# Mixer tail: convolution and attention output projections, sub-layer norm overlapped with the end of attention, small subtractions moved from GpSimd to VectorE

A Trainium2 kernel in Tile, reviewed for correctness before it was run.

## The reference

~~~python
import math
import jax, jax.numpy as jnp
from jax import lax
import numpy as np
D_MODEL = 1024
BATCH = 1
SEQ = 1024
DEPTH = 1
CHUNK = 64
Q_BLOCK = 128
CONV_WIDTH = D_MODEL // 2
CONV_K = 3
DA_HEADS = 4
DA_HEAD_DIM = 64
DA_V_DIM = 2 * DA_HEAD_DIM
DA_QK_WIDTH = 2 * DA_HEADS * DA_HEAD_DIM
DA_V_WIDTH = DA_HEADS * DA_V_DIM
D_FF = 2816
ROPE_THETA = 10000.0
NORM_EPS = 1e-6
LAMBDA_STD = 0.1
IN_SPLITS = [CONV_WIDTH, CONV_WIDTH, CONV_WIDTH, DA_QK_WIDTH, DA_QK_WIDTH, DA_V_WIDTH, D_MODEL, D_MODEL]
IN_WIDTH = sum(IN_SPLITS)
kernel_name = "hybrid_conv_diffattn_macaron_block"
def rms_norm(x, g):
    xf = x.astype(jnp.float32)
    y = xf * lax.rsqrt(jnp.mean(xf * xf, axis=-1, keepdims=True) + NORM_EPS)
    return (y * g.astype(jnp.float32)).astype(x.dtype)
def swiglu(x, w_gate, w_up, w_down):
    return (jax.nn.silu(x @ w_gate) * (x @ w_up)) @ w_down
def rope_tables(seq, dim):
    inv_freq = 1.0 / (ROPE_THETA ** (jnp.arange(0, dim, 2, dtype=jnp.float32) / dim))
    ang = jnp.arange(seq, dtype=jnp.float32)[:, None] * inv_freq[None, :]
    return jnp.cos(ang)[:, None, :], jnp.sin(ang)[:, None, :]
def apply_rope(x, cos, sin):
    xf = x.astype(jnp.float32)
    x1, x2 = jnp.split(xf, 2, axis=-1)
    out = jnp.concatenate([x1 * cos - x2 * sin, x2 * cos + x1 * sin], axis=-1)
    return out.astype(x.dtype)
def short_gated_conv(xc, b_gate, c_gate, conv_w):
    z = c_gate * xc
    rhs = conv_w[:, None, :].astype(z.dtype)
    zc = lax.conv_general_dilated(z, rhs, window_strides=(1,), padding=[(CONV_K - 1, 0)],
                                  dimension_numbers=('NWC', 'WIO', 'NWC'),
                                  feature_group_count=z.shape[-1])
    return b_gate * zc
def diff_attention(q, k, v, lam):
    bsz, seq = q.shape[0], q.shape[1]
    nb = seq // Q_BLOCK
    scale = 1.0 / math.sqrt(DA_HEAD_DIM)
    k_chunk = jnp.arange(seq) // CHUNK
    qb = q.reshape(bsz, nb, Q_BLOCK, 2 * DA_HEADS, DA_HEAD_DIM).transpose(1, 0, 2, 3, 4)
    def block(args):
        q_blk, blk_idx = args
        s = jnp.einsum('bqhd,bkhd->bhqk', q_blk, k).astype(jnp.float32) * scale
        q_chunk = (blk_idx * Q_BLOCK + jnp.arange(Q_BLOCK)) // CHUNK
        mask = k_chunk[None, :] <= q_chunk[:, None]
        s = jnp.where(mask[None, None], s, -jnp.inf)
        p = jax.nn.softmax(s, axis=-1).reshape(bsz, DA_HEADS, 2, Q_BLOCK, seq)
        a = p[:, :, 0] - lam * p[:, :, 1]
        return jnp.einsum('bhqk,bkhe->bqhe', a.astype(v.dtype), v)
    o = lax.map(block, (qb, jnp.arange(nb)))
    return o.transpose(1, 0, 2, 3, 4).reshape(bsz, seq, DA_HEADS, DA_V_DIM)
def setup_inputs(seed: int = 0) -> dict:
    key = jax.random.key(seed)
    ks = jax.random.split(key, 24)
    f32 = jnp.float32
    def w(k, shape, fan_in):
        return jax.random.normal(k, shape, f32) * (fan_in ** -0.5)
    def gain(k, shape):
        return 1.0 + 0.02 * jax.random.normal(k, shape, f32)
    L = DEPTH
    return {
        "x": jax.random.normal(ks[0], (BATCH, SEQ, D_MODEL), f32),
        "norm_ffn1": gain(ks[1], (L, D_MODEL)),
        "ffn1_gate": w(ks[2], (L, D_MODEL, D_FF), D_MODEL),
        "ffn1_up": w(ks[3], (L, D_MODEL, D_FF), D_MODEL),
        "ffn1_down": w(ks[4], (L, D_FF, D_MODEL), D_FF),
        "norm_mix": gain(ks[5], (L, D_MODEL)),
        "w_in": w(ks[6], (L, D_MODEL, IN_WIDTH), D_MODEL),
        "b_gate": 0.01 * jax.random.normal(ks[7], (L, 2 * D_MODEL), f32),
        "conv_w": w(ks[8], (L, CONV_K, CONV_WIDTH), CONV_K),
        "w_conv_out": w(ks[9], (L, CONV_WIDTH, D_MODEL), CONV_WIDTH),
        "lambda_q1": LAMBDA_STD * jax.random.normal(ks[10], (L, DA_HEAD_DIM), f32),
        "lambda_k1": LAMBDA_STD * jax.random.normal(ks[11], (L, DA_HEAD_DIM), f32),
        "lambda_q2": LAMBDA_STD * jax.random.normal(ks[12], (L, DA_HEAD_DIM), f32),
        "lambda_k2": LAMBDA_STD * jax.random.normal(ks[13], (L, DA_HEAD_DIM), f32),
        "subln_g": gain(ks[14], (L, DA_V_DIM)),
        "w_attn_out": w(ks[15], (L, DA_V_WIDTH, D_MODEL), DA_V_WIDTH),
        "w_o": w(ks[16], (L, D_MODEL, D_MODEL), D_MODEL),
        "norm_ffn2": gain(ks[17], (L, D_MODEL)),
        "ffn2_gate": w(ks[18], (L, D_MODEL, D_FF), D_MODEL),
        "ffn2_up": w(ks[19], (L, D_MODEL, D_FF), D_MODEL),
        "ffn2_down": w(ks[20], (L, D_FF, D_MODEL), D_FF),
        "norm_final": gain(ks[21], (D_MODEL,)),
    }
def reference(x, norm_ffn1, ffn1_gate, ffn1_up, ffn1_down, norm_mix, w_in, b_gate, conv_w,
              w_conv_out, lambda_q1, lambda_k1, lambda_q2, lambda_k2, subln_g, w_attn_out, w_o,
              norm_ffn2, ffn2_gate, ffn2_up, ffn2_down, norm_final):
    bsz, seq, _ = x.shape
    cos, sin = rope_tables(seq, DA_HEAD_DIM)
    split_pts = list(np.cumsum(IN_SPLITS)[:-1])
    h = x
    for l in range(DEPTH):
        h = h + 0.5 * swiglu(rms_norm(h, norm_ffn1[l]), ffn1_gate[l], ffn1_up[l], ffn1_down[l])
        u = rms_norm(h, norm_mix[l])
        proj = u @ w_in[l]
        xc, bg, cg, q, k, v, g_conv, g_attn = jnp.split(proj, split_pts, axis=-1)
        y_conv = short_gated_conv(xc, bg, cg, conv_w[l]) @ w_conv_out[l]
        q = apply_rope(q.reshape(bsz, seq, 2 * DA_HEADS, DA_HEAD_DIM), cos, sin)
        k = apply_rope(k.reshape(bsz, seq, 2 * DA_HEADS, DA_HEAD_DIM), cos, sin)
        v = v.reshape(bsz, seq, DA_HEADS, DA_V_DIM)
        lambda_init = 0.8 - 0.6 * math.exp(-0.3 * l)
        lam = (jnp.exp(jnp.sum(lambda_q1[l].astype(jnp.float32) * lambda_k1[l].astype(jnp.float32)))
               - jnp.exp(jnp.sum(lambda_q2[l].astype(jnp.float32) * lambda_k2[l].astype(jnp.float32)))
               + lambda_init)
        o = diff_attention(q, k, v, lam)
        o = rms_norm(o, subln_g[l]) * (1.0 - lambda_init)
        y_attn = o.reshape(bsz, seq, DA_V_WIDTH) @ w_attn_out[l]
        g_conv = jax.nn.sigmoid(g_conv + b_gate[l, :D_MODEL])
        g_attn = jax.nn.sigmoid(g_attn + b_gate[l, D_MODEL:])
        h = h + (g_conv * y_conv + g_attn * y_attn) @ w_o[l]
        h = h + 0.5 * swiglu(rms_norm(h, norm_ffn2[l]), ffn2_gate[l], ffn2_up[l], ffn2_down[l])
    return rms_norm(h, norm_final)
_drawn_inputs = setup_inputs
def setup_inputs(seed=0):
    import zlib
    import numpy as np
    out = dict(_drawn_inputs(seed))
    spreads = {}
    factors = {'norm_ffn1': 4.77,
     'b_gate': 26.346,
     'lambda_q1': 200.0,
     'subln_g': 41.768,
     'norm_ffn2': 21.657,
     'norm_final': 20.915,
     'lambda_q2': 43.28,
     'lambda_k2': 8.0}
    for name, (base, spread) in spreads.items():
        noise = np.random.default_rng([zlib.crc32(name.encode()), seed]).standard_normal(out[name].shape)
        drawn = base * np.exp(spread * noise) if base else spread * noise
        out[name] = __import__('jax').numpy.asarray(drawn.astype(out[name].dtype))
    for name, factor in factors.items():
        out[name] = (out[name] * factor).astype(out[name].dtype)
    return out
~~~

## The kernel before

This version passed the check below.

Parts that the change does not touch are left out, as marked.

~~~python
import math
from collections import deque
from contextlib import ExitStack
import numpy as np
import concourse.bass as bass
import concourse.tile as tile
from concourse import mybir
from concourse._compat import with_exitstack
from concourse.masks import make_identity
F32 = mybir.dt.float32
F32R = mybir.dt.float32r
AF = mybir.ActivationFunctionType
ALU = mybir.AluOpType
AX = mybir.AxisListType
P = 128
SEQ = 1024
TH = 512
D = 1024
DFF = 2816
NFP = DFF // 256
NWP = 20
EPS = 1e-6
HEADS = 4
LAM_INIT = 0.8 - 0.6 * math.exp(-0.3 * 0)
NEG_BIG = -1.5e38
C_G1, C_GM, C_G2, C_GF = 0, 8, 16, 24
C_BG = 32
C_CW = 48
C_SUB = 60
C_N = 61
ORDER = (2, 1, 7, 6, 4, 5, 3)
A_STEPS = {7: (((0, 0), (0, 0), (1, 0), -1),), 6: (((0, 0), (1, 1), (0, 0), -1),), 5: (((1, 0), (1, 0), (1, 1), 1),)}
A_POST = {6: (((0, 1), (0, 1), (0, 0), -1),)}
A_USE = {1: (0, 0), 2: (0, 1), 3: (0, 1), 4: (1, 1), 5: (1, 0), 6: (0, 0), 7: (0, 0)}
B_STEPS = {7: (((0, 1), (1, 1), (0, 1), -1),), 6: (((0, 0), (0, 1), (0, 0), 1),),
           4: (((1, 0), (1, 0), (0, 0), -1),), 5: (((0, 0), (1, 1), (0, 0), -1),)}
B_USE = {1: (0, 0), 2: (1, 0), 3: (1, 1), 4: (1, 0), 5: (0, 0), 6: (0, 0), 7: (0, 1), 9: (0, 1)}
CHAIN = {2: "z", 1: "x", 7: "w", 6: "x", 4: "w", 5: "x", 3: "x"}
HEADS_OF = (2, 1, 7)
TAKES = {2: (0, 0), 1: (0, 0), 7: (1, 1), 6: (1, 0), 4: (1, 0), 5: (1, 1), 3: (0, 1)}
LAST = {(0, 0): 1, (1, 0): 4, (1, 1): 5, (0, 1): 3}
A_FIRST = {2: (0, 1), 1: (0, 0), 7: (1, 0), 6: (1, 1)}
C_FIRST = {2: (0, 0), 7: (1, 1), 6: (1, 0), 3: (0, 1)}
PLAIN = {(0, 0): 1, (1, 0): 2, (0, 1): 9, (1, 1): 3}
# ... lines 45 to 93 left out
class Stream(Operands):
    def __init__(self, k, src, chunks):
        super().__init__(k)
        self.src, self.chunks = src, chunks
        self.raw = {}
    def load(self, x):
        i, c = x
        j0, j1 = self.chunks[c]
# ... lines 102 to 114 left out
class K:
    BUFS = {"Q": 19, "A": 4, "F": 4, "C": 10}
    AHEAD = 4
    BG = 4
    HP = 400
    def __init__(self, ctx, tc, io):
# ... lines 121 to 124 left out
        ep = lambda **kw: ctx.enter_context(tc.tile_pool(**kw))
# ... lines 126 to 134 left out
    def t(self, tag, shape, dtype=F32, bufs=None):
        self.n += 1
        return self.sb.tile(shape, dtype, tag=tag, name=f"{tag}_{self.n}", bufs=bufs or self.BUFS.get(tag, 1))
    def C(self, dtype=F32):
        return self.t("C", [P, TH], dtype)
    PS_BUFS = {"ps": 1, "sc": 2, "ot": 1, "at": 2}
    def ps(self, tag="ps"):
        self.n += 1
        w = SEQ if tag == "sc" else TH
        return self.psum.tile([P, w], F32, tag=tag, name=f"{tag}_{self.n}", bufs=self.PS_BUFS[tag])
    def psd(self):
        kind = ("sc", "at", "sc", "ps", "half", "ot", "half", "at")[self.rot % 8]
        self.rot += 1
# ... lines 148 to 154 left out
    def dt(self, name, shape):
        return self.dram.tile(shape, F32, tag=name, name=name)
# ... lines 157 to 167 left out
    def background(self, n=None):
        for _ in range(min(len(self.bg), n or self.BG)):
            self.bg.popleft()()
    def share(self, key, frac):
        a = self.acc.get(key, 0.0) + frac
        hit = a >= 1.0 - 1e-9
        self.acc[key] = a - 1.0 if hit else a
        return hit
    def tt(self, out, a, b, op, pool=0.0, key="tt"):
        e = self.nc.gpsimd if self.share(key, pool) else self.nc.vector
        e.tensor_tensor(out, a, b, op)
    def split(self, src, hi, lo, hi_act=1.0, lo_pool=0.0, key="s"):
        if self.share(key + "h", hi_act):
            self.nc.scalar.copy(hi, src)
# ... lines 182 to 187 left out
    def make_a(self, i, get, nk):
# ... lines 189 to 191 left out
        return o
    def mm3(self, ps, a, b, nk, first=True):
        hi, lo = b
        mm = lambda *x, **kw: self.nc.tensor.matmul(*x, skip_group_check=True, **kw)
        for k in range(nk):
            mm(ps, a[:, 0, k], hi[:, k], start=first and k == 0, stop=False)
            mm(ps, a[:, 0, k], lo[:, k], start=False, stop=False)
            mm(ps, a[:, 1, k], hi[:, k], start=False, stop=k == nk - 1)
    def load_raw(self, src):
        r = self.t("Q", [P, 2, 8, P])
        self.nc.sync.dma_start(r, src)
        return r
    def pair_jobs(self, raw, B, done, single=None):
        nc = self.nc
        C, bank = {}, {}
# ... lines 207 to 235 left out
    def plain_jobs(self, raws, B, dones):
        made, acc = {}, {}
        def job(x, o, t, n, kk):
# ... lines 239 to 259 left out
            return prep, run
        return [job(x, o, t, n, kk) for t in range(2) for n, kk in enumerate((t, 1 - t)) for x in range(len(raws)) for o in range(2)]
    def two(self, a, b):
        return [x for ab in zip(a, b) for x in ab]
    def res(self, nks, W, B, key, h, scale, done, ahead=None, pre=None):
        nc = self.nc
        bank = {}
        steps = [(i, c) for i in ORDER for c in range(len(nks))]
        end = len(nks) - 1
        def job(m, i, c, j):
            nk = nks[c]
            get = lambda o, k: W(o, k, c)[:, :nk, j * P : (j + 1) * P]
            both = lambda o, k: W(o, k, c)[:, :nk, j * P : (j + 2) * P]
            def prep():
                if m == 0 and j == 0:
                    B.get(key(i, c))
                if j == 0 and m + 1 < len(steps):
                    B.plan(key(*steps[m + 1]))
                if j % 2 == 0:
                    self.a_sums(A_STEPS.get(i, ()), both)
# ... lines 280 to 283 left out
            def run(a):
                b = B.get(key(i, c))
                if m == j == 0:
                    self.fixed = True
                if c == 0 and i in HEADS_OF:
                    if CHAIN[i] == "x":
                        if j % 2 == 0:
                            bank["sc"] = self.ps("sc")
                        bank["x", j] = bank["sc"][:, j % 2 * TH : (j % 2 + 1) * TH]
                    else:
                        bank[CHAIN[i], j] = self.ps(("at", "ps", "at", "ot")[j])
                ps = bank[CHAIN[i], j]
                self.mm3(ps, a, b, nk, c == 0 and i in HEADS_OF)
                self.background(2 if i in (2, 1, 7, 6) else None)
                if c < end:
# ... lines 299 to 304 left out
                if LAST[o, t] == i != 1:
                    done(o, t, j)
                if m == len(steps) - 1 and j == 3:
                    self.fixed, self.rot, self.halves = False, 0, deque()
            return prep, run
        for m, (i, c) in enumerate(steps):
            if ahead is not None:
                for x in range(2) if m == 0 else (1,):
                    if m + x < len(steps):
                        ahead(*steps[m + x])
            if (i, c) == (5, end) and pre is not None:
                pre()
            for j in range(4):
                self.submit(*job(m, i, c, j))
    def add_square(self, st, t, sq):
        if t not in st:
            st[t] = [sq, 1]
            return
        a = st[t][0]
        if st[t][1] == 1:
            self.nc.vector.scalar_tensor_tensor(a, a, D * EPS / P, sq, ALU.add, ALU.add)
        else:
            self.tt(a, a, sq, ALU.add)
        st[t][1] += 1
    def rstd(self, ps, n, width):
        nc = self.nc
        y = self.C()[:, :width]
        v = self.C()[:, :width]
        nc.scalar.activation(y, ps, AF.Abs_reciprocal_sqrt, scale=1.0 / n)
        nc.vector.scalar_tensor_tensor(v, ps, 0.5 / n, y, ALU.mult, ALU.mult)
        nc.vector.tensor_tensor(v, v, y, ALU.mult)
        nc.vector.scalar_tensor_tensor(v, v, -1.5, y, ALU.add, ALU.mult)
        return v
    def rstd_light(self, ps, n):
        nc = self.nc
        y, v, a = self.C(), self.C(), self.C()
        nc.scalar.activation(y, ps, AF.Abs_reciprocal_sqrt, bias=self.eps, scale=1.0 / n)
        nc.vector.tensor_scalar(v, ps, 0.5 / n, 0.5 * EPS, ALU.mult, ALU.add)
        nc.scalar.activation(a, y, AF.Square)
        nc.gpsimd.tensor_tensor(v, a, v, ALU.mult)
        nc.vector.scalar_tensor_tensor(a, v, -1.5, y, ALU.add, ALU.mult)
        return a
    def setup(self):
        nc = self.nc
        self.cst = self.t("cst", [P, C_N])
        nc.sync.dma_start(self.cst, self.io["consts"])
        self.ones = self.t("ones", [P, P])
        nc.vector.memset(self.ones, 1.0)
        self.eps = self.t("eps", [P, 1])
        nc.vector.memset(self.eps, EPS)
        self.ng = self.t("ng", [P, 32])
        nc.vector.tensor_scalar(self.ng, self.cst[:, 0:32], -1.0, None, ALU.mult)
    def ffn_loads(self, wg, wu):
        return [self.load_raw(wg[0]), self.load_raw(wu[0])]
    def ffn_in(self, raws, B, wg, wu, gd, j0=0):
        nc = self.nc
        for j in range(j0, NFP):
            rg, ru = raws
            G = {}
# ... lines 364 to 369 left out
            def up_done(o, t, c, G=G, j=j):
                self.tt(G[o, t], G[o, t], c, ALU.mult)
                self.finished(G, o, t, gd, j)
            def up_single(o, t, ps, G=G, j=j):
                nc.vector.tensor_tensor(G[o, t], G[o, t], ps, ALU.mult)
                self.finished(G, o, t, gd, j)
            if j == 0:
                jobs = self.plain_jobs((rg, ru), B, (gate_done, up_done))
            else:
                jobs = self.two(self.pair_jobs(rg, B, gate_done, gate_single), self.pair_jobs(ru, B, up_done, up_single))
            for n, (p, r) in enumerate(jobs):
                if n == 2 and j + 1 < NFP:
                    raws = [self.load_raw(wg[j + 1]), self.load_raw(wu[j + 1])]
                self.submit(p, r)
    def finished(self, G, o, t, gd, j):
        nc = self.nc
        G[o, t, "done"] = True
        i = {(0, 0): 1, (1, 0): 2, (1, 1): 3}.get((o, t))
        if i:
            nc.sync.dma_start(gd[i][:, j, :], G[o, t])
        if not all((a, b, "done") in G for a in range(2) for b in range(2)):
            return
        t1, t2, t4, t3 = self.C(), self.C(), self.C(), G[0, 1]
        for i, d, a, b, op in ((5, t1, G[0, 1], G[0, 0], ALU.subtract), (7, t3, G[1, 1], G[0, 1], ALU.subtract),
                               (6, t2, t3, G[0, 0], ALU.add), (4, t4, G[1, 0], t2, ALU.subtract)):
            self.tt(d, a, b, op)
            nc.sync.dma_start(gd[i][:, j, :], d)
    CH = ((0, 3), (3, 7), (7, 11))
    def ffn_out(self, hsrc, gd, wd, done, pre=None):
        nc = self.nc
        h = done.h = [[None, None], [None, None]]
        B = Stream(self, gd, self.CH)
        W = {}
        def ahead(i, c):
            B.load((i, c))
            if i in A_FIRST:
                o, kk = A_FIRST[i]
                j0, j1 = self.CH[c]
                W[o, kk, c] = self.t("Q", [P, j1 - j0, TH])
                nc.sync.dma_start(W[o, kk, c], wd[kk, o, :, j0:j1, :])
            if i in C_FIRST and c == 1:
                o, t = C_FIRST[i]
                h[o][t] = self.t("Q", [P, 4, TH])
                nc.sync.dma_start(h[o][t], hsrc[o][t])
        self.res([b - a for a, b in self.CH], lambda *x: W[x], B, lambda i, c: (i, c), h, 0.5, done, ahead, pre)
    def load_h(self, src):
        h = [[None, None], [None, None]]
        for t in range(2):
            for o in range(2):
                h[o][t] = self.t("Q", [P, 4, TH])
                self.nc.sync.dma_start(h[o][t], src[o][t])
        return h
class Finish:
# ... lines 423 to 459 left out
class Start:
    def __init__(self, k, x, wg, wu, gd):
        nc = k.nc
        self.k, self.gd = k, gd
# ... lines 464 to 484 left out
    WARM = 20
# ... lines 486 to 506 left out
    def apply(self, t, o):
        for j in range(4):
            u = self.h[o][t][:, j]
            self.k.nc.vector.scalar_tensor_tensor(u, u, self.gain(o, j, True), self.r[t], ALU.mult, ALU.mult)
    def weights(self, x, o, kk):
        k = self.k
        k.na += 1
# ... lines 514 to 537 left out
    def run(self, load):
        k = self.k
        XO = [(0, 0), (0, 1), (1, 0), (1, 1)]
        B = self.B.get
# ... lines 542 to 604 left out
class Mixer:
# ... lines 606 to 637 left out
    def rope_done(self, which, p):
        k, nc = self.k, self.k.nc
        X = {}
# ... lines 641 to 663 left out
    def conv_done(self, j):
        k, nc = self.k, self.k.nc
        X, Z = {}, {}
        def done(o, t, c):
            X[o, t] = c
            if (1 - o, t) not in X:
                return
            z = Z[t] = k.t("C", [P, TH + 2])
            k.tt(z[:, 2:], X[1, t], X[0, t], ALU.mult)
            if len(Z) < 2:
                return
            nc.gpsimd.memset(Z[0][:, 0:2], 0.0)
            nc.vector.tensor_copy(Z[1][:, 0:2], Z[0][:, TH:])
            w = lambda a: k.cst[:, C_CW + 3 * j + a : C_CW + 3 * j + a + 1]
# ... lines 678 to 684 left out
    def bg_done(self, jp):
# ... lines 686 to 691 left out
        return done
    def gate_bias(self, w, j, o):
        c = C_BG + 8 * w + j + 4 * o
        return self.k.cst[:, c : c + 1]
    def gate_done(self, w, j):
        k, nc = self.k, self.k.nc
        def done(o, t, c):
            if w == 0:
                nc.scalar.activation(c, c, AF.Sigmoid, bias=self.gate_bias(w, j, o))
            nc.sync.dma_start(self.gd[w][j][:, 2 * o + t, :], c)
        return done
    PAIRS = ([("g", 0, j) for j in range(4)]
# ... lines 704 to 706 left out
    def loads(self):
        k = self.k
        r = [k.load_raw(k.io["w_in"][0]), k.load_raw(k.io["w_in"][1])]
        self.cs = k.t("Q", [P, 2, SEQ])
        k.nc.sync.dma_start(self.cs, k.io["rope"])
        return r
    def done(self, idx):
# ... lines 714 to 716 left out
                "b": lambda: self.bg_done(pr[1]), "g": lambda: self.gate_done(pr[1], pr[2])}[pr[0]]()
    def head(self, h):
        k, nc = self.k, self.k.nc
        p, c0 = h // 2, 2 * (h % 2)
        kst = k.t("Q", [P, 2, SEQ], F32R)
        v = k.t("Q", [P, 2, 8, P], F32R)
        self.kv[h] = (kst, v)
        for s in range(2):
            kds = []
            for a in range(2):
                kd = k.C()
                for r in range(2):
                    nc.sync.dma_start(kd[64 * r : 64 * r + 64, :], self.qk["k", p][c0 + s][:, a * TH : (a + 1) * TH])
                kds.append(kd)
            yield
            for a, kd in enumerate(kds):
                ks = kst[:, s, a * TH : (a + 1) * TH]
                nc.scalar.copy(ks, kd)
                nc.gpsimd.tensor_tensor(ks[64:128], kd[64:128], ks[64:128].bitcast(F32), ALU.subtract)
                yield
        vraws = []
        for a in range(2):
            vraws.append(k.C())
            nc.sync.dma_start(vraws[a], self.vd[h][:, a * TH : (a + 1) * TH])
        yield
        for a, vraw in enumerate(vraws):
            tp = k.ps("at")
            for b in range(4):
                nc.tensor.transpose(tp[:, b * P : (b + 1) * P], vraw[:, b * P : (b + 1) * P], self.ident)
            src = tp.rearrange("p (b n) -> p b n", n=P)
            k.split(src, v[:, 0, 4 * a : 4 * a + 4], v[:, 1, 4 * a : 4 * a + 4], 1.0, 0.0, "v")
            yield
    def load_q(self, h, qp):
        k, nc = self.k, self.k.nc
        p, c0 = h // 2, 2 * (h % 2)
        qraw = k.t("C", [P, 2, 256])
        for r in range(2):
            nc.sync.dma_start(qraw[64 * r : 64 * r + 64], self.qk["q", p][c0 : c0 + 2, :, qp * 256 : (qp + 1) * 256].rearrange("s f n -> f s n"))
        qs = self.qs[h, qp] = k.t("A", [P, 2, 2, 256], F32R)
        yield
        nc.scalar.copy(qs[:, 0], qraw)
        nc.gpsimd.tensor_tensor(qs[:, 1], qraw, qs[:, 0].bitcast(F32), ALU.subtract)
    def score(self, h, qp, qb, s):
        k, nc = self.k, self.k.nc
        qs, kst = self.qs[h, qp], self.kv[h][0]
        n = (2 * qp + qb + 1) * P
        sc = k.ps("sc")
        for a in range(0, n, TH):
            w = min(TH, n - a)
            for hl in range(2):
                nc.tensor.matmul(sc[:, a : a + w], qs[:, hl, s, qb * P : (qb + 1) * P], kst[:, s, a : a + w],
                                 start=hl == 0, stop=hl == 1 and a + w < n)
        nc.tensor.matmul(sc[:, n - 64 : n], self.mask[:, 0:128], self.mask[:, 128:192], start=False, stop=True)
        self.sc[h, qp, qb, s] = sc[:, :n]
    def peak(self, h, qp, qb, s):
        k, nc = self.k, self.k.nc
        sc = self.sc[h, qp, qb, s]
        if s == 0:
            self.e[h, qp, qb] = k.t("Q", [P, 2, SEQ]), k.t("sm", [P, 8], bufs=4)
        sm = self.e[h, qp, qb][1]
        nc.vector.tensor_reduce(sm[:, s : s + 1], sc, AX.X, ALU.max)
    def expo(self, h, qp, qb, s):
        k, nc = self.k, self.k.nc
        sc = self.sc.pop((h, qp, qb, s))
        e, sm = self.e[h, qp, qb]
        nc.scalar.mul(sm[:, 2 + s : 3 + s], sm[:, s : s + 1], -0.125)
        nc.scalar.activation(e[:, s, : sc.shape[1]], sc, AF.Exp, bias=sm[:, 2 + s : 3 + s], scale=0.125, accum_out=sm[:, 4 + s : 5 + s])
    def scaled(self, h, qp, qb):
        k, nc = self.k, self.k.nc
        e, sm = self.e[h, qp, qb]
        n = (2 * qp + qb + 1) * P
        nc.vector.reciprocal(sm[:, 6:7], sm[:, 4:5])
        nc.gpsimd.tensor_scalar(e[:, 0, :n], e[:, 0, :n], sm[:, 6:7], 1.0, ALU.mult, ALU.mult)
    def combine(self, h, qp, qb):
        k, nc = self.k, self.k.nc
# ... lines 792 to 796 left out
    def turn(self, h, qp, i):
# ... lines 798 to 801 left out
        for b in range(2):
            for qb in range(2):
                if not (i == qp and b == 1 and qb == 0):
                    e = self.e[h, qp, qb][0]
                    nc.tensor.transpose(tp[:, b, qb], e[:, 0, (2 * i + b) * P : (2 * i + b + 1) * P], self.ident)
        self.tp[h, qp, i] = tp
    def turned(self, h, qp, i):
        k = self.k
        if i > qp:
            return
        tp = self.tp.pop((h, qp, i))
        at = self.at[h, qp, i] = k.t("A", [P, 2, 2, 2, P], F32R)
        if i == qp:
            for b in range(2):
                k.split(tp[:, b, b:], at[:, 0, b, b:], at[:, 1, b, b:], 1.0, 0.0, "at")
            for qb in range(2):
                self.e.pop((h, qp, qb))
        else:
            k.split(tp, at[:, 0], at[:, 1], 1.0, 0.0, "at")
    def av(self, h, qp, i):
        k, nc = self.k, self.k.nc
        if i > qp:
            return
        at = self.at.pop((h, qp, i))
        v = self.kv[h][1]
        if i == 0:
            self.ot[h, qp] = k.ps("ot")[:, :256]
        ot = self.ot[h, qp]
        for b in range(2):
            f = 1 if i == qp and b == 1 else 0
            for m, (x, y) in enumerate(((0, 0), (0, 1), (1, 0))):
                nc.tensor.matmul(ot[:, f * P :], v[:, x, 2 * i + b], at[:, y, b, f:].rearrange("p q n -> p (q n)"),
                                 start=i == 0 and b == 0 and m == 0, stop=i == qp and b == 1 and m == 2)
    def result(self, h, qp):
        k, nc = self.k, self.k.nc
        osb = k.C()[:, :256]
        nc.scalar.activation(osb, self.ot.pop((h, qp)), AF.Copy)
        q0 = (qp % 2) * 256
        nc.sync.dma_start(self.od[h // 2][qp // 2][:, h % 2, q0 : q0 + 256], osb)
    def settle(self):
        if self.ready is not None:
            self.ready()
            self.ready = None
    def attend(self, fill, late):
        self.tp, self.at, self.ot = {}, {}, {}
        units = [(h, qp) for h in range(HEADS) for qp in (range(4) if h % 2 == 0 else range(3, -1, -1))]
        for i, _ in enumerate(self.head(0)):
            if i in self.FIRST:
                fill()
        for _ in self.load_q(*units[0]):
            pass
        empty = iter(())
        nxt = empty
        last = None
        for n in range(len(units) + 2):
            u = units[n] if n < len(units) else None
            p = units[n - 1] if 0 < n <= len(units) else None
            on = lambda f, x, *a: f(*x, *a) if x is not None else None
            ql = self.load_q(*units[n + 1]) if n + 1 < len(units) else empty
            if n % 4 == 1 and n // 4 + 1 < HEADS:
                nxt = self.head(n // 4 + 1)
            next(nxt, None)
            if n >= 13:
                next(late, None)
            next(ql, None)
            on(self.score, u, 0, 0)
            self.settle()
            fill()
            on(self.peak, u, 0, 0)
            on(self.expo, u, 0, 0)
            on(self.score, u, 0, 1)
            self.settle()
            if last is not None:
                self.av(*last, last[1])
                self.result(*last)
# ... lines 877 to 880 left out
            on(self.scaled, u, 0)
            fill()
            next(nxt, None)
            if n >= 13:
                next(late, None)
            on(self.score, u, 1, 0)
            self.settle()
            on(self.turn, p, 1)
            on(self.peak, u, 1, 0)
            on(self.turned, p, 1)
            on(self.expo, u, 1, 0)
            if p is not None and p[1] > 0:
                self.av(*p, 0)
            fill()
            next(ql, None)
            on(self.score, u, 1, 1)
            self.settle()
            on(self.turn, p, 2)
            on(self.peak, u, 1, 1)
            on(self.turned, p, 2)
            on(self.combine, u, 0)
            on(self.expo, u, 1, 1)
            on(self.scaled, u, 1)
            if p is not None and p[1] > 1:
                self.av(*p, 1)
            fill()
            on(self.turn, p, 3)
            on(self.turned, p, 3)
            self.settle()
            if p is not None and p[1] > 2:
                self.av(*p, 2)
            on(self.combine, u, 1)
            next(nxt, None)
            if n >= 13:
                next(late, None)
            last = p
    def plain(self, idxs, f):
        k, nc = self.k, self.k.nc
        H = {(0, 0): f.B.get(1), (1, 0): f.B.get(2), (1, 1): f.B.get(3)}
        for x in ((0, 1),):
            u = k.t("Q", [P, 4, TH])
            nc.sync.dma_start(u, f.ud[x])
            hi, lo = k.t("Q", [P, 4, TH], F32R), k.t("Q", [P, 4, TH], F32R)
            for c in range(4):
                k.split(u[:, c], hi[:, c], lo[:, c], 0.7, 0.5, "pl")
            H[x] = hi, lo
        todo = [(i, o) for i in idxs for o in range(2)]
        raw = {}
        def weights(i, o):
            if i not in raw:
                raw[i] = k.load_raw(k.io["w_in"][i])
            r = []
            for kk in range(2):
                a = k.t("F", [P, 2, 4, P], F32R)
                k.split(raw[i][:, o, 4 * kk : 4 * kk + 4, :], a[:, 0], a[:, 1], 1.0, 0.5, "pw")
                r.append(a)
            return r
        ws = weights(*todo[0])
        yield
        for n, (i, o) in enumerate(todo):
            a = ws
            _, w, j = self.PAIRS[i]
            for t in range(2):
                self.settle()
                ps = k.ps()
                c = 0
                for kk in range(2) if t == 0 else (1, 0):
                    hi, lo = H[kk, t]
                    for q in range(4):
                        for x, y in ((0, hi), (0, lo), (1, hi)):
                            nc.tensor.matmul(ps, a[kk][:, x, q], y[:, q], start=c == 0, stop=c == 23)
                            c += 1
                        if c == 24:
                            def ready(ps=ps, o=o, t=t, w=w, j=j):
                                g = k.C()
                                nc.scalar.copy(g, ps)
                                nc.sync.dma_start(self.gd[w][j][:, 2 * o + t, :], g)
                            self.ready = ready
                        if q % 2:
                            yield
                if t == 0 and n + 1 < len(todo):
                    ws = weights(*todo[n + 1])
                if t == 1 and o == 0 and i + 1 in idxs:
                    raw[i + 1] = k.load_raw(k.io["w_in"][i + 1])
        self.settle()
    def split_y(self, src):
        k = self.k
        r = k.t("Q", [P, 2, 2, TH], F32R)
        for j in range(2):
            k.split(src[:, j], r[:, 0, j], r[:, 1, j], 0.7, 0.4, "y")
        return r
    def merge(self, w, yq, wsrc, m):
        k, nc = self.k, self.k.nc
        def weights(n, j, o):
            raw = k.t("C", [P, 4, P])
            nc.sync.dma_start(raw, wsrc[j][:, o])
            a = k.t("FA"[n % 2] if w == 1 else "F", [P, 2, 4, P], F32R)
            k.split(raw, a[:, 0], a[:, 1], 1.0, 0.5 if w == 0 else 0.0, "ma")
            return a
        def gates(j, o, t):
            g = k.C()
            nc.sync.dma_start(g, self.gd[w][j][:, 2 * o + t, :])
            if w == 1:
                nc.scalar.activation(g, g, AF.Sigmoid, bias=self.gate_bias(w, j, o))
            return g
        todo = [(j, o) for j in range(4) for o in range(2)]
        if w == 0:
            seq = [(x, t) for n in range(0, 8, 2) for t in range(2) for x in todo[n : n + 2]]
        else:
            seq = [(x, t) for t in (1, 0) for x in todo]
        ws = {x: weights(n, *x) for n, x in enumerate(todo[:2])}
        for n, ((j, o), t) in enumerate(seq):
            g = gates(j, o, t)
            a = ws[j, o]
            self.settle()
            ps = k.psd() if self.dense else k.ps()
            c = 0
            for kk in range(4):
                if c == 6:
                    yield
                b = yq[kk // 2][t]
                for x, y in ((0, 0), (0, 1), (1, 0)):
                    nc.tensor.matmul(ps, a[:, x, kk], b[:, y, kk % 2], start=c == 0, stop=c == 11)
                    c += 1
            if len(ws) < 8 and (w == 1 or n % 4 > 1):
                ws[todo[len(ws)]] = weights(len(ws), *todo[len(ws)])
            ms = m[o][t][:, j]
            if w == 0:
                def ready(ms=ms, ps=ps, g=g):
                    nc.scalar.copy(ms, ps)
                    nc.gpsimd.tensor_tensor(ms, ms, g, ALU.mult)
                self.ready = ready
                if self.dense:
                    self.settle()
            else:
                nc.vector.tensor_tensor(g, ps, g, ALU.mult)
                k.tt(ms, ms, g, ALU.add)
            yield
    NPLAIN = 4
    FIRST = (4, 5, 6, 7)
    def run(self, raws, f, load_h, done, pre):
        k, nc, io = self.k, self.k.nc, self.k.io
        B = f.B
        self.kv, self.qs, self.e, self.sc = {}, {}, {}, {}
        self.ready, self.dense = None, False
        raws = list(raws)
        ns = NWP - self.NPLAIN
        def project(jobs):
            for n, (p, r) in enumerate(jobs):
                if n == 2 and len(raws) < ns:
                    raws.append(k.load_raw(io["w_in"][len(raws)]))
                k.submit(p, r)
        project(k.plain_jobs(raws[:2], B, [self.done(0), self.done(1)]))
        for idx in range(2, ns):
            project(k.pair_jobs(raws[idx], B, self.done(idx)))
        k.flush()
        ET = mybir.EngineType
        with k.tc.manual_schedule(engines={ET.PE, ET.DVE, ET.Activation, ET.Pool}):
            m = [[k.t("Q", [P, 4, TH]) for t in range(2)] for a_ in range(2)]
            yq = [[None, None], [None, None]]
            def values():
                for t in range(2):
                    for a in range(2):
                        yq[a][t] = k.t("Q", [P, 2, 2, TH], F32R)
                        y = [k.C(), k.C()]
                        for j in range(2):
                            nc.sync.dma_start(y[j], self.yd[a][t][:, j])
                        yield
                        for j in range(2):
                            k.split(y[j], yq[a][t][:, 0, j], yq[a][t][:, 1, j], 1.0, 1.0, "y")
            oq = [[None, None], [None, None]]
            def normed():
                Y = {}
                for t in (1, 0):
                    Y[t] = k.t("Q", [P, 4, TH])
                    for a in range(2):
                        nc.sync.dma_start(Y[t][:, 2 * a : 2 * a + 2], self.od[a][t])
                for t in (1, 0):
                    pss = []
                    for a in range(2):
                        oq[a][t] = k.t("Q", [P, 2, 2, TH], F32R)
                    for i in range(4):
                        sq = k.C()
                        nc.scalar.activation(sq, Y[t][:, i], AF.Square)
                        pss.append(k.psd())
                        nc.tensor.matmul(pss[i], k.ones, sq, start=True, stop=True)
                        yield
                    for i in range(4):
                        y = Y[t][:, i]
                        r = k.rstd_light(pss[i], P)
                        nc.vector.scalar_tensor_tensor(y, y, self.gsub, r, ALU.mult, ALU.mult)
                        k.split(y, oq[i // 2][t][:, 0, i % 2], oq[i // 2][t][:, 1, i % 2], 1.0, 0.0, "oq")
                        yield
            def filling():
                yield from self.plain(range(ns, NWP), f)
                for _ in late:
                    pass
                yield from self.merge(0, yq, io["w_conv_out"], m)
            late = values()
            fill = filling()
            next(fill)
            self.attend(lambda: next(fill, None), late)
            self.settle()
        self.dense = True
        k.rot, k.halves = 0, deque()
        for _ in normed():
            next(fill, None)
            next(fill, None)
        for _ in fill:
            pass
        for _ in self.merge(1, oq, io["w_attn_out"], m):
            pass
        W = {}
        for o, kk in A_FIRST.values():
            W[o, kk] = k.t("Q", [P, 4, TH])
            nc.sync.dma_start(W[o, kk], io["w_o"][kk, o])
        done.h = load_h()
        Bm = Blocks(k, 4)
        Bm.q = m
        k.res([4], lambda o, kk, c: W[o, kk], Bm, lambda i, c: i, done.h, 1.0, done, None, pre)
@with_exitstack
def block_kernel(ctx, tc, io):
    k = K(ctx, tc, io)
    quads = lambda name: [[k.dt(f"{name}{o}{t}", [P, 4, TH]) for t in range(2)] for o in range(2)]
    gquads = lambda name: {i: k.dt(f"{name}{i}", [P, NFP, TH]) for i in ORDER}
    h1d, h2d = quads("h1d"), quads("h2d")
    g1d, g2d = gquads("g1d"), gquads("g2d")
    xq = [[io["x"][o, t] for t in range(2)] for o in range(2)]
    raws = {}
    k.setup()
    ET = mybir.EngineType
    with tc.manual_schedule(engines={ET.PE, ET.DVE, ET.Activation, ET.Pool}):
        f = Start(k, xq, io["ffn1_gate"][0], io["ffn1_up"][0], g1d)
        r = f.run(lambda: [k.load_raw(io[n][1]) for n in ("ffn1_gate", "ffn1_up")])
    k.ffn_in(r, f.B, io["ffn1_gate"], io["ffn1_up"], g1d, 1)
    f = FinishMix(k, C_GM, h1d)
    mix = Mixer(k)
    mix.constants()
    k.ffn_out(xq, g1d, io["ffn1_down"], f, lambda: raws.update(m=mix.loads()))
    f2 = Finish(k, C_G2, h2d)
    mix.run(raws["m"], f, lambda: k.load_h(h1d), f2,
            lambda: raws.update(f2=k.ffn_loads(io["ffn2_gate"], io["ffn2_up"])))
    k.ffn_in(raws["f2"], f2.B, io["ffn2_gate"], io["ffn2_up"], g2d)
    f = FinishOut(k, C_GF, None)
    k.ffn_out(h2d, g2d, io["ffn2_down"], f)
    k.flush()
    k.background(100)
def _pairs(w, cols):
    kt = w.shape[0] // P
    a = w.reshape(kt, P, -1, P)[:, :, cols]
    a = a.reshape(kt, P, len(cols) // 2, 2, P)
    return np.ascontiguousarray(a.transpose(2, 1, 3, 0, 4))
def _quads(w):
# ... lines 1134 to 1138 left out
def _rope():
# ... lines 1140 to 1143 left out
    return np.stack([np.tile(cos.T, (4, 1)), np.tile(sin.T, (4, 1))], axis=1)
def _w_in(w):
    c = {"xc": 0, "bg": 512, "cg": 1024, "q": 1536, "k": 2048, "v": 2560, "gc": 3072, "ga": 4096}
    tiles = []
    for kind, *r in Mixer.PAIRS:
        if kind in "kq":
            for half in range(2):
                tiles.append(np.concatenate([c[kind] + (4 * r[0] + i) * 64 + 32 * half + np.arange(32) for i in range(4)]))
        elif kind == "v":
            tiles += [c["v"] + (2 * r[0] + o) * P + np.arange(P) for o in range(2)]
# ... lines 1154 to 1160 left out
def kernel(**inputs):
    import concourse.bacc as bacc
    from concourse.bass_utils import run_bass_kernel_spmd
    i = {n: np.asarray(a) for n, a in inputs.items()}
    seq = list(range(DFF // P))
    far = [0, 4, 1, 5, 2, 6, 3, 7]
    def down(w):
# ... lines 1168 to 1191 left out
    io = {n: nc.dram_tensor(f"in_{n}", a.shape, F32, kind="ExternalInput").ap() for n, a in arrays.items()}
    io["out"] = nc.dram_tensor("out_0", (2, 2, P, 4, TH), F32, kind="ExternalOutput").ap()
# ... lines 1194 to 1200 left out
~~~

## The change

The change shortens the stretch between attention and the output projection. `merge` becomes `conv_out` and `attn_out`: attention weights are loaded as two large tiles, attention gates are fetched four blocks at a time, and the convolution result is gated straight out of PSUM. `normed` takes one sequence half at a time, and a `tail` generator runs the weight loads and half 1's norm inside the last attention turns, since head 3 finishes queries 2 and 3 first. Low-part subtractions and two multiplies move from GpSimd to VectorE.

~~~diff
--- before.py
+++ after.py
@@ -334,15 +334,15 @@
         nc.vector.scalar_tensor_tensor(v, ps, 0.5 / n, y, ALU.mult, ALU.mult)
         nc.vector.tensor_tensor(v, v, y, ALU.mult)
         nc.vector.scalar_tensor_tensor(v, v, -1.5, y, ALU.add, ALU.mult)
         return v
-    def rstd_light(self, ps, n):
+    def rstd_light(self, ps, n, a):
         nc = self.nc
-        y, v, a = self.C(), self.C(), self.C()
+        y, v = self.C(), self.C()
         nc.scalar.activation(y, ps, AF.Abs_reciprocal_sqrt, bias=self.eps, scale=1.0 / n)
         nc.vector.tensor_scalar(v, ps, 0.5 / n, 0.5 * EPS, ALU.mult, ALU.add)
         nc.scalar.activation(a, y, AF.Square)
-        nc.gpsimd.tensor_tensor(v, a, v, ALU.mult)
+        nc.vector.tensor_tensor(v, a, v, ALU.mult)
         nc.vector.scalar_tensor_tensor(a, v, -1.5, y, ALU.add, ALU.mult)
         return a
     def setup(self):
         nc = self.nc
@@ -731,9 +731,9 @@
             yield
             for a, kd in enumerate(kds):
                 ks = kst[:, s, a * TH : (a + 1) * TH]
                 nc.scalar.copy(ks, kd)
-                nc.gpsimd.tensor_tensor(ks[64:128], kd[64:128], ks[64:128].bitcast(F32), ALU.subtract)
+                nc.vector.tensor_tensor(ks[64:128], kd[64:128], ks[64:128].bitcast(F32), ALU.subtract)
                 yield
         vraws = []
         for a in range(2):
             vraws.append(k.C())
@@ -754,9 +754,9 @@
             nc.sync.dma_start(qraw[64 * r : 64 * r + 64], self.qk["q", p][c0 : c0 + 2, :, qp * 256 : (qp + 1) * 256].rearrange("s f n -> f s n"))
         qs = self.qs[h, qp] = k.t("A", [P, 2, 2, 256], F32R)
         yield
         nc.scalar.copy(qs[:, 0], qraw)
-        nc.gpsimd.tensor_tensor(qs[:, 1], qraw, qs[:, 0].bitcast(F32), ALU.subtract)
+        nc.vector.tensor_tensor(qs[:, 1], qraw, qs[:, 0].bitcast(F32), ALU.subtract)
     def score(self, h, qp, qb, s):
         k, nc = self.k, self.k.nc
         qs, kst = self.qs[h, qp], self.kv[h][0]
         n = (2 * qp + qb + 1) * P
@@ -912,8 +912,12 @@
             on(self.combine, u, 1)
             next(nxt, None)
             if n >= 13:
                 next(late, None)
+            if n >= 16:
+                for _ in range(2):
+                    next(late, None)
+                    fill()
             last = p
     def plain(self, idxs, f):
         k, nc = self.k, self.k.nc
         H = {(0, 0): f.B.get(1), (1, 0): f.B.get(2), (1, 1): f.B.get(3)}
@@ -921,9 +925,9 @@
             u = k.t("Q", [P, 4, TH])
             nc.sync.dma_start(u, f.ud[x])
             hi, lo = k.t("Q", [P, 4, TH], F32R), k.t("Q", [P, 4, TH], F32R)
             for c in range(4):
-                k.split(u[:, c], hi[:, c], lo[:, c], 0.7, 0.5, "pl")
+                k.split(u[:, c], hi[:, c], lo[:, c], key="pl")
             H[x] = hi, lo
         todo = [(i, o) for i in idxs for o in range(2)]
         raw = {}
         def weights(i, o):
@@ -931,9 +935,9 @@
                 raw[i] = k.load_raw(k.io["w_in"][i])
             r = []
             for kk in range(2):
                 a = k.t("F", [P, 2, 4, P], F32R)
-                k.split(raw[i][:, o, 4 * kk : 4 * kk + 4, :], a[:, 0], a[:, 1], 1.0, 0.5, "pw")
+                k.split(raw[i][:, o, 4 * kk : 4 * kk + 4, :], a[:, 0], a[:, 1], key="pw")
                 r.append(a)
             return r
         ws = weights(*todo[0])
         yield
@@ -962,61 +966,83 @@
                     ws = weights(*todo[n + 1])
                 if t == 1 and o == 0 and i + 1 in idxs:
                     raw[i + 1] = k.load_raw(k.io["w_in"][i + 1])
         self.settle()
-    def split_y(self, src):
-        k = self.k
-        r = k.t("Q", [P, 2, 2, TH], F32R)
-        for j in range(2):
-            k.split(src[:, j], r[:, 0, j], r[:, 1, j], 0.7, 0.4, "y")
-        return r
-    def merge(self, w, yq, wsrc, m):
-        k, nc = self.k, self.k.nc
-        def weights(n, j, o):
-            raw = k.t("C", [P, 4, P])
-            nc.sync.dma_start(raw, wsrc[j][:, o])
-            a = k.t("FA"[n % 2] if w == 1 else "F", [P, 2, 4, P], F32R)
-            k.split(raw, a[:, 0], a[:, 1], 1.0, 0.5 if w == 0 else 0.0, "ma")
-            return a
-        def gates(j, o, t):
-            g = k.C()
-            nc.sync.dma_start(g, self.gd[w][j][:, 2 * o + t, :])
-            if w == 1:
-                nc.scalar.activation(g, g, AF.Sigmoid, bias=self.gate_bias(w, j, o))
-            return g
+    def conv_out(self, yq, m):
+        k, nc = self.k, self.k.nc
         todo = [(j, o) for j in range(4) for o in range(2)]
-        if w == 0:
-            seq = [(x, t) for n in range(0, 8, 2) for t in range(2) for x in todo[n : n + 2]]
-        else:
-            seq = [(x, t) for t in (1, 0) for x in todo]
-        ws = {x: weights(n, *x) for n, x in enumerate(todo[:2])}
+        ws, gs = {}, {}
+        def load(n):
+            if n < 16:
+                (j, o), t = seq[n]
+                if t == 0:
+                    raw = k.t("C", [P, 4, P])
+                    nc.sync.dma_start(raw, k.io["w_conv_out"][j][:, o])
+                    a = ws[j, o] = k.t("F", [P, 2, 4, P], F32R)
+                    k.split(raw, a[:, 0], a[:, 1], key="ma")
+                g = gs[n] = k.C()
+                nc.sync.dma_start(g, self.gd[0][j][:, 2 * o + t, :])
+        seq = [(x, t) for x in todo for t in range(2)]
+        load(0)
         for n, ((j, o), t) in enumerate(seq):
-            g = gates(j, o, t)
-            a = ws[j, o]
+            load(n + 1)
+            a, g = ws[j, o], gs.pop(n)
             self.settle()
             ps = k.psd() if self.dense else k.ps()
-            c = 0
-            for kk in range(4):
-                if c == 6:
-                    yield
-                b = yq[kk // 2][t]
-                for x, y in ((0, 0), (0, 1), (1, 0)):
-                    nc.tensor.matmul(ps, a[:, x, kk], b[:, y, kk % 2], start=c == 0, stop=c == 11)
-                    c += 1
-            if len(ws) < 8 and (w == 1 or n % 4 > 1):
-                ws[todo[len(ws)]] = weights(len(ws), *todo[len(ws)])
-            ms = m[o][t][:, j]
-            if w == 0:
-                def ready(ms=ms, ps=ps, g=g):
-                    nc.scalar.copy(ms, ps)
-                    nc.gpsimd.tensor_tensor(ms, ms, g, ALU.mult)
-                self.ready = ready
-                if self.dense:
-                    self.settle()
-            else:
+            self.block(ps, a, yq, t)
+            if not self.dense:
+                yield
+            def ready(ms=m[o][t][:, j], ps=ps, g=g):
+                nc.vector.tensor_tensor(ms, ps, g, ALU.mult)
+            self.ready = ready
+            if self.dense:
+                self.settle()
+            yield
+    def block(self, ps, a, yq, t):
+        c = 0
+        for kk in range(4):
+            b = yq[kk // 2][t]
+            for x, y in ((0, 0), (0, 1), (1, 0)):
+                self.k.nc.tensor.matmul(ps, a[:, x, kk], b[:, y, kk % 2], start=c == 0, stop=c == 11)
+                c += 1
+    def attn_loads(self):
+        k, nc = self.k, self.k.nc
+        self.wa = []
+        for i in range(2):
+            w = k.t("Q", [P, 2, 2, 4, P])
+            for x in range(2):
+                nc.sync.dma_start(w[:, x], k.io["w_attn_out"][2 * i + x])
+            self.wa.append(w)
+    def attn_out(self, oq, m):
+        k, nc = self.k, self.k.nc
+        todo = [(j, o) for j in range(4) for o in range(2)]
+        ws, gs = {}, {}
+        def weights(n):
+            j, o = todo[n]
+            a = ws[j, o] = k.t("FA"[n % 2], [P, 2, 4, P], F32R)
+            k.split(self.wa[j // 2][:, j % 2, o], a[:, 0], a[:, 1], key="ma")
+        def gates(j):
+            g = gs[j] = k.t("Q", [P, 4, TH])
+            nc.sync.dma_start(g, self.gd[1][j])
+        def sigmoid(j, o, t):
+            g = gs[j][:, 2 * o + t]
+            nc.scalar.activation(g, g, AF.Sigmoid, bias=self.gate_bias(1, j, o))
+        for j in range(2):
+            gates(j)
+        for n in range(2):
+            weights(n)
+        for t in (1, 0):
+            for n, (j, o) in enumerate(todo):
+                if t == 1 and n in (2, 4):
+                    gates(n // 2 + 1)
+                sigmoid(j, o, t)
+                ps = k.psd()
+                self.block(ps, ws[j, o], oq, t)
+                if t == 1 and n + 2 < 8:
+                    weights(n + 2)
+                g, ms = gs[j][:, 2 * o + t], m[o][t][:, j]
                 nc.vector.tensor_tensor(g, ps, g, ALU.mult)
                 k.tt(ms, ms, g, ALU.add)
-            yield
     NPLAIN = 4
     FIRST = (4, 5, 6, 7)
     def run(self, raws, f, load_h, done, pre):
         k, nc, io = self.k, self.k.nc, self.k.io
@@ -1046,51 +1072,58 @@
                         for j in range(2):
                             nc.sync.dma_start(y[j], self.yd[a][t][:, j])
                         yield
                         for j in range(2):
-                            k.split(y[j], yq[a][t][:, 0, j], yq[a][t][:, 1, j], 1.0, 1.0, "y")
+                            k.split(y[j], yq[a][t][:, 0, j], yq[a][t][:, 1, j], key="y")
             oq = [[None, None], [None, None]]
-            def normed():
-                Y = {}
-                for t in (1, 0):
-                    Y[t] = k.t("Q", [P, 4, TH])
-                    for a in range(2):
-                        nc.sync.dma_start(Y[t][:, 2 * a : 2 * a + 2], self.od[a][t])
-                for t in (1, 0):
-                    pss = []
-                    for a in range(2):
-                        oq[a][t] = k.t("Q", [P, 2, 2, TH], F32R)
-                    for i in range(4):
-                        sq = k.C()
-                        nc.scalar.activation(sq, Y[t][:, i], AF.Square)
-                        pss.append(k.psd())
-                        nc.tensor.matmul(pss[i], k.ones, sq, start=True, stop=True)
-                        yield
-                    for i in range(4):
-                        y = Y[t][:, i]
-                        r = k.rstd_light(pss[i], P)
-                        nc.vector.scalar_tensor_tensor(y, y, self.gsub, r, ALU.mult, ALU.mult)
-                        k.split(y, oq[i // 2][t][:, 0, i % 2], oq[i // 2][t][:, 1, i % 2], 1.0, 0.0, "oq")
-                        yield
+            def normed(t):
+                Y = k.t("Q", [P, 4, TH])
+                for a in range(2):
+                    nc.sync.dma_start(Y[:, 2 * a : 2 * a + 2], self.od[a][t])
+                    oq[a][t] = k.t("Q", [P, 2, 2, TH], F32R)
+                yield
+                todo = []
+                def square(i):
+                    sq = k.C()
+                    nc.scalar.activation(sq, Y[:, i], AF.Square)
+                    ps = k.psd() if self.dense else k.ps("sc")[:, :TH]
+                    nc.tensor.matmul(ps, k.ones, sq, start=True, stop=True)
+                    todo.append((sq, ps))
+                square(0)
+                yield
+                for i in range(4):
+                    if i < 3:
+                        square(i + 1)
+                    sq, ps = todo.pop(0)
+                    y = Y[:, i]
+                    r = k.rstd_light(ps, P, sq)
+                    nc.vector.scalar_tensor_tensor(y, y, self.gsub, r, ALU.mult, ALU.mult)
+                    k.split(y, oq[i // 2][t][:, 0, i % 2], oq[i // 2][t][:, 1, i % 2], key="oq")
+                    yield
             def filling():
                 yield from self.plain(range(ns, NWP), f)
-                for _ in late:
-                    pass
-                yield from self.merge(0, yq, io["w_conv_out"], m)
-            late = values()
+                for _ in range(5):
+                    next(late, None)
+                yield from self.conv_out(yq, m)
+            def tail():
+                yield from values()
+                yield
+                self.attn_loads()
+                yield from normed(1)
+            late = tail()
             fill = filling()
             next(fill)
             self.attend(lambda: next(fill, None), late)
             self.settle()
         self.dense = True
         k.rot, k.halves = 0, deque()
-        for _ in normed():
+        for _ in late:
             next(fill, None)
+        for _ in normed(0):
             next(fill, None)
         for _ in fill:
             pass
-        for _ in self.merge(1, oq, io["w_attn_out"], m):
-            pass
+        self.attn_out(oq, m)
         W = {}
         for o, kk in A_FIRST.values():
             W[o, kk] = k.t("Q", [P, 4, TH])
             nc.sync.dma_start(W[o, kk], io["w_o"][kk, o])
~~~

## The check

The check is the build for the chip, then a run in the instruction-level simulator with its race detector on. The run must end, and the outputs must be finite and agree with the reference within bounds. The ways it can end:

A. it passes
B. a data race: two accesses to the same memory (SBUF, PSUM or DRAM) that nothing orders, a PSUM bank conflict among them
C. a semaphore race: a wait that different increments can meet, or an increment or clear that is not ordered with a wait and can change what the wait sees
D. deadlock or hang: instructions wait on each other for ever, whether the build finds the cycle, the simulator stops, or the run times out
E. NaN or inf turns up in an output or on the way
F. wrong values: finite, but they differ from the reference by more than the check allows
G. a read of memory that was never written or still holds another tile's data, or an access out of bounds
H. the build refuses the kernel: no space, an operand or instruction that the hardware rules do not allow, or a check of the builder such as low-precision accumulation
I. the chip stops the program with an error

## The review, before the run

**Order of `od` writes against the new early norm (highest risk).** `normed(1)` loads `Y` with `nc.sync.dma_start(Y[:, 2 * a : 2 * a + 2], self.od[a][t])`. For a=1, t=1 this needs the results of units (2,2), (2,3), (3,3) and (3,2). Head 3 runs `range(3, -1, -1)`, so (3,3) is unit 12 and (3,2) is unit 13. `result(*last)` in turn n handles unit n-2. Unit 13 is therefore stored in the middle of turn 15.

The steps of `late` run as follows. `values()` yields four times and `tail` once more, so the sixth `next` runs `attn_loads` and the `Y` loads. The unchanged `if n >= 13: next(late, None)` occurs three times per turn. Turn 13 gives steps 1 to 3 and turn 14 gives steps 4 to 6. The `Y` load is thus issued at the end of turn 14, before unit 13's `result`.

Tile orders accesses as the code issues them. The later store becomes a write after the read, so no semaphore makes the load wait for it. `od[1][1][:, 1, 0:256]` has never been written when it is read. The other three quarters were written by turn 14, and the build has no evident reason to object.

**The fill count makes this worse.** `plain` has 8 items of 8 yields, 64 in all. Fills number 4 (`FIRST`) plus 4 per turn, so fill 65, the first of turn 15, ends `plain`. It then runs `for _ in range(5): next(late, None)`. `late` has already advanced 7 times, so steps 8 to 12 complete all of `normed(1)`, still before `result` of unit 13. The added `n >= 16` steps find `late` empty. The unwritten columns pass through Square, the ones matmul and the splits into `oq[1][1]`.

**Q slots (19).** At the end of turn 14 the count is at most H 8, head 3's pair 2, unit 14's `e` 2 and `yq` 4, which is 16. Two `wa` and `Y` make 19. H is released by fill 64's matmuls, before `oq` and `m` need slots. Unit 13's `e` was last read by `turn(p, 2)`. No slot cycle found.

**PSUM `sc` (2 slots).** In turn 15, `square(0)` holds one and `score(u, 0, 0)` the other. `square(1)` waits for the readers of the first. Those readers, in `rstd_light`, run on ScalarE and VectorE and do not depend on `square(1)`'s matmul. PE stalls but does not deadlock.

**PSUM `ps` (1 slot).** `conv_out` settles the previous `ready` before taking the next bank. The switch to `dense` leaves at most one pending block, which the next fill settles.

**C, F and A slots.** `rstd_light` now writes its result over `sq` after the matmul has read it, an ordered WAR. `attn_out` uses `"FA"[n % 2]`, so its eight weights fill F 4 and A 4 exactly, and all stay live into the t=0 pass. Earlier holders are released by then.

**Layouts.** `wa` is `[P, 2, 2, 4, P]`, 8 KiB like the other Q tiles, and `self.wa[j // 2][:, j % 2, o]` matches the old `wsrc[j][:, o]`. `gates(n // 2 + 1)` at n = 2 and 4 loads j = 2 and 3 before use. Gate index `2 * o + t` is unchanged.

**Engine moves.** `ks[64:128]` and `kd[64:128]` start in the same quadrant, so the two-input VectorE rule in the Trainium skill page "VectorE: DVE Perf Modes" holds. The PSUM gating takes only one PSUM input.

**Numerics.** The formulas are unchanged; only engines and staging differ.

**Least trust:** the sixth `next(late)`, which reads `od[1][1]` one turn too early. Never-written bytes are NaN in the simulator, so the symptom could also be reported as NaN. The first wrong event is the read itself.

Chances: A 7, B 3, C 1, D 6, E 29, F 7, G 44, H 2, I 1.

Forecast: G.

## The result

The version produced NaN or inf.

~~~text
NonfiniteError: od11_3226 has 32768 nan elements, 25%
~~~

## The repair

A later version passed the same check. Against the failing version:

~~~diff
--- before.py
+++ after.py
@@ -909,19 +909,19 @@
             self.settle()
             if p is not None and p[1] > 2:
                 self.av(*p, 2)
             on(self.combine, u, 1)
             next(nxt, None)
             if n >= 13:
                 next(late, None)
             if n >= 16:
                 for _ in range(2):
-                    next(late, None)
+                    next(self.tail, None)
                     fill()
             last = p
     def plain(self, idxs, f):
         k, nc = self.k, self.k.nc
         H = {(0, 0): f.B.get(1), (1, 0): f.B.get(2), (1, 1): f.B.get(3)}
         for x in ((0, 1),):
             u = k.t("Q", [P, 4, TH])
             nc.sync.dma_start(u, f.ud[x])
             hi, lo = k.t("Q", [P, 4, TH], F32R), k.t("Q", [P, 4, TH], F32R)
@@ -1095,35 +1095,32 @@
                         square(i + 1)
                     sq, ps = todo.pop(0)
                     y = Y[:, i]
                     r = k.rstd_light(ps, P, sq)
                     nc.vector.scalar_tensor_tensor(y, y, self.gsub, r, ALU.mult, ALU.mult)
                     k.split(y, oq[i // 2][t][:, 0, i % 2], oq[i // 2][t][:, 1, i % 2], key="oq")
                     yield
             def filling():
                 yield from self.plain(range(ns, NWP), f)
-                for _ in range(5):
-                    next(late, None)
+                for _ in late:
+                    pass
                 yield from self.conv_out(yq, m)
-            def tail():
-                yield from values()
-                yield
-                self.attn_loads()
-                yield from normed(1)
-            late = tail()
+            late = values()
+            self.tail = normed(1)
             fill = filling()
             next(fill)
             self.attend(lambda: next(fill, None), late)
             self.settle()
         self.dense = True
         k.rot, k.halves = 0, deque()
-        for _ in late:
+        for _ in self.tail:
             next(fill, None)
+        self.attn_loads()
         for _ in normed(0):
             next(fill, None)
         for _ in fill:
             pass
         self.attn_out(oq, m)
         W = {}
         for o, kk in A_FIRST.values():
             W[o, kk] = k.t("Q", [P, 4, TH])
             nc.sync.dma_start(W[o, kk], io["w_o"][kk, o])
~~~

## Which parts matter

Each of these was run through the same check:

- the repair without its part at lines 918 to 918 (from `next(late, None)`) of the failing version: passed the check

## Why

**The fault.** The changed code chains `yield from normed(1)` behind `values()` in one generator, `tail()`, and assigns it to `late`. Two places step `late` before it runs out: the unchanged `if n >= 13: next(late, None)`, visible three times per turn, and the five steps in `filling()`. By count, the added `n >= 16` steps and the loop after `attend` find it empty. Those steppers were placed for `values()`, which reads only `self.yd`. `normed(1)` reads `self.od[a][1]`, which attention is still filling.

**When the last quarter is stored.** `od[1][1]` gets four stores from `result`: units (2,2), (2,3), (3,3) and (3,2). Head 3 runs `range(3, -1, -1)`, so (3,3) is unit 12 and (3,2) is unit 13. Within turn n, `last` is unit n-2, so unit 12 is stored in turn 14 and unit 13 in turn 15.

**When it is read.** `values()` yields four times. Step 5 ends it and stops at the bare `yield`. Step 6 runs `attn_loads` and issues the `Y` loads. Turn 13 makes steps 1 to 3 and turn 14 makes steps 4 to 6, the sixth at the end of turn 14. The load of `od[1][1]` therefore comes after the store of (3,3) and before the store of (3,2).

Tile derives dependencies from the order of the code, so it saw a read followed by a write and had nothing to make the load wait for the store of (3,2). `od[1][1][:, 1, 0:256]` was never written at that point. The simulator fills such memory with NaN.

**The message.** `Y[:, 2 * a : 2 * a + 2]` is 128 × 2 × 512 = 131072 elements. One store covers 128 × 256 = 32768, which is 25%. "od11_3226 has 32768 nan elements, 25%" is exactly one missing store. A read before unit 12's store would miss more, and one after unit 13's store would miss none.

**The repair.** The second hunk cures the fault: `late = values()` and `self.tail = normed(1)` take the norm off the steppers that start at turn 13. The run that leaves `next(late, None)` at line 918 still passed. There `late` is already exhausted, so all of `normed(1)` runs after `attend`.

The first hunk is therefore not part of the cure. It only starts the norm inside the loop again, at the end of turn 16, after unit 13's store in turn 15. In both forms the load follows all four stores in the code, so Tile orders it behind them. This removes the fault and does not merely silence the check.

By count, `for _ in late: pass` in place of five steps changes nothing once `late` is `values()`, since five steps already exhaust it. Moving `self.attn_loads()` does not affect the `od` order; whether it was needed for slots was not run. The engine moves, the gating out of PSUM, `conv_out` and `attn_out` are untouched by the repair.

**Not settled.** Lines 877 to 880 of the turn loop are left out, so the step counts cover only the visible calls. The 25% supports them independently.

## On a chip

Yes: the load is placed ahead of the store in the program itself, so on a chip `normed(1)` would take whatever that DRAM scratch held for head 3, query pair 2, and feed it into the attention output. This rests on the code. What those bytes would hold on a chip, and so whether the result is finite, is not shown.

## The review in hindsight

The review found the cause and chose the neighbouring letter. Its step count ("The `Y` load is thus issued at the end of turn 14, before unit 13's `result`") and the range it named, `od[1][1][:, 1, 0:256]`, match the 25% in the message.

The step that went wrong is the last one. "The first wrong event is the read itself" is true, but the letter was taken from it and not from what the simulator would report. The review's own preceding sentence, "Never-written bytes are NaN in the simulator", already pointed to the other outcome. Here the read of the DRAM tile `od11` met NaN, and the first report is then of a non-finite value.

No deadlock showed: the build finished and the simulator ran far enough to read `od11`. What follows that read was not run in the failing version.

## What to carry to other kernels

When a stage is appended to a generator that other code already steps, recount every stepper and compare the first step of the new stage with the last store of what it reads. Tile orders accesses as the code issues them, so a load traced before its store becomes a write after a read, and nothing makes the load wait for that store. A NaN count that equals the size of one store suggests that one store was missing; the order of the stores in the code then points to which.
